# A change to a kernel

A Trainium2 kernel in Tile. Each change is traced through the code before it is run; then its result is given, and at the end why.

## The inputs

From the reference program:

~~~python
D_MODEL = 1024
BATCH = 1
SEQ = 1024
DEPTH = 1
CHUNK = 64
Q_BLOCK = 128
EPS = 1e-6
CONV_WIDTH = D_MODEL
CONV_KERNEL = 31
GLA_HEADS = 4
GLA_DK = D_MODEL // 2 // GLA_HEADS
GLA_DV = D_MODEL // GLA_HEADS
GLA_RANK = 16
GLA_GATE_NORM = 16.0
DIFF_HEADS = 8
DIFF_HD = D_MODEL // DIFF_HEADS // 2
DIFF_VD = 2 * DIFF_HD
FFN_HIDDEN = -(-8 * D_MODEL // (3 * 256)) * 256
IN_SPLITS = (
    CONV_WIDTH, CONV_WIDTH,
    GLA_HEADS * GLA_DK, GLA_HEADS * GLA_DK,
    GLA_HEADS * GLA_DV, GLA_HEADS * GLA_DV,
    GLA_RANK,
    DIFF_HEADS * 2 * DIFF_HD, DIFF_HEADS * 2 * DIFF_HD,
    DIFF_HEADS * DIFF_VD,
    D_MODEL, D_MODEL, D_MODEL,
)
IN_OFFSETS = tuple(sum(IN_SPLITS[:i + 1]) for i in range(len(IN_SPLITS) - 1))
IN_WIDTH = sum(IN_SPLITS)
kernel_name = 'hybrid_conv_gla_diffattn_streaming'
_first_inputs = setup_inputs
_narrow_inputs = setup_inputs
~~~

The reference program's inputs, by name, type and shape:

~~~text
x: float32 [1, 1024, 1024]
norm_mix_g: float32 [1, 1024]
w_in: float32 [1, 1024, 11280]
conv_dw: float32 [1, 31, 1024]
conv_ln_g: float32 [1, 1024]
conv_ln_b: float32 [1, 1024]
w_conv_out: float32 [1, 1024, 1024]
gla_wf_up: float32 [1, 16, 512]
gla_bf: float32 [1, 512]
gla_norm_g: float32 [1, 256]
diff_lq1: float32 [1, 64]
diff_lk1: float32 [1, 64]
diff_lq2: float32 [1, 64]
diff_lk2: float32 [1, 64]
diff_norm_g: float32 [1, 128]
w_out: float32 [1, 1024, 1024]
norm_ffn_g: float32 [1, 1024]
w_ffn_in: float32 [1, 1024, 5632]
w_ffn_out: float32 [1, 2816, 1024]
final_norm_g: float32 [1024]
~~~

## The kernel

This version passes the check below.

~~~python
from collections import deque
import concourse.bass as bass
import concourse.tile as tile
from concourse import mybir
F32 = mybir.dt.float32
F32R = mybir.dt.float32r
U8 = mybir.dt.uint8
AF = mybir.ActivationFunctionType
ALU = mybir.AluOpType
AX = mybir.AxisListType
PSUM = bass.MemoryType.PSUM
DRAM = bass.MemoryType.DRAM
P = 128
S = 1024
D = 1024
KT = D // P
NT = S // P
HALF = 512
TAPS = 31
NH = 4
DK = 128
DV = 256
ND = 8
FT = 22
EPS = 1e-6
NEG = -3.0e38
LAMBDA_INIT = 0.2
O_VAL, O_GATE = 0, 1024
O_GQ, O_GK, O_GV, O_OG, O_F = 2048, 2560, 3072, 4096, 5120
O_DQ = 5136
O_DK, O_DV = O_DQ + 1024, O_DQ + 2048
O_MC, O_MG, O_MD = O_DQ + 3072, O_DQ + 4096, O_DQ + 5120
P_DW, P_MIX, P_LNG, P_LNB, P_FFN, P_BF, P_GN, P_DN, P_LQ = 0, 248, 256, 264, 272, 280, 284, 286, 287
P_END = P_LQ + 256
def units():
    out = []
    for h in range(NH):
        out += [("A", h), ("CV", 2 * h), ("V", h), ("OG", h), ("CV", 2 * h + 1), ("MG", h)]
    for j in range(ND // 2):
        out += [("DV", j), ("QK", 2 * j), ("MD", j), ("QK", 2 * j + 1)]
    out += [("MC", u) for u in range(4)]
    out += [("PW", u) for u in range(4)]
    out += [("WO", u) for u in range(4)]
    for j in range(FT // 2):
        out += [("FG", j), ("FU", j)]
        if j:
            out.append(("FO", j - 1))
    out.append(("FO", FT // 2 - 1))
    return out
UNITS = units()
def body(nc, tc, I, out):
    x_d, w_d, wf_d, wfup_d, par_d, cst_d, msk_d, fng_d = I
    vec, act, pe, pool, sp = nc.vector, nc.scalar, nc.tensor, nc.gpsimd, nc.sync
    cpool = tc.alloc_tile_pool(name="cpool", bufs=1)
    big = tc.alloc_tile_pool(name="big", bufs=4)
    wp = tc.alloc_tile_pool(name="wp", bufs=2)
    dram = tc.alloc_tile_pool(name="dram", bufs=1, space=DRAM)
    ps = tc.alloc_tile_pool(name="ps", bufs=4, space=PSUM)
    yp = tc.alloc_tile_pool(name="yp", bufs=2)
    mix = tc.alloc_tile_pool(name="mix", bufs=1)
    y2 = lambda name: yp.tile([P, HALF], F32, tag="y2", name=name)
    cst = cpool.tile([P, 2 * P + 8], F32, name="cst")
    par = cpool.tile([P, P_END], F32, name="par")
    msk = cpool.tile([P, P], U8, name="msk")
    sm = cpool.tile([P, 32], F32, name="sm")
    sp.dma_start(cst, cst_d)
    sp.dma_start(par, par_d)
    ident = cst[:, 0:P]
    one = cst[:, 2 * P:2 * P + 1].broadcast_to([P, P])
    ones = cst[:, P:2 * P]
    mhalf = cpool.tile([P, 8], F32, name="mhalf")
    vec.memset(mhalf, -0.5)
    c_d = dram.tile([KT, P, S], F32, name="c_d")
    s_d = dram.tile([P, S], F32, name="s_d")
    y_d = dram.tile([KT, P, S], F32, name="y_d")
    g_d = dram.tile([KT, P, S], F32, name="g_d")
    def bank():
        return ps.tile([P, HALF], F32, tag="pb", name="pb", bufs=4)
    def bank2():
        return ps.tile([P, 2 * HALF], F32, tag="sc", name="sc", bufs=2)
    def f(ap):
        return ap.bitcast(F32)
    def hilo(hi, lo, src):
        act.copy(hi, src)
        vec.tensor_tensor(out=lo, in0=src, in1=f(hi), op=ALU.subtract)
    def mm3(o, ah, al, bh, bl, start, stop):
        pe.matmul(o, ah, bh, start=start, stop=False)
        pe.matmul(o, ah, bl, start=False, stop=False)
        pe.matmul(o, al, bh, start=False, stop=stop)
    def rstd(dst, ss, n, width):
        vec.tensor_scalar(out=dst, in0=ss, scalar1=1.0 / n, scalar2=EPS, op0=ALU.mult, op1=ALU.add)
        pool.tensor_tensor(out=dst, in0=dst, in1=mhalf[:, 0:width], op=ALU.pow)
    ready = deque()
    state = {"n": 0, "gen": None}
    def pieces(i):
        wh = wp.tile([P, 2048], F32R, tag="wh", name="wh")
        wl = wp.tile([P, 2048], F32R, tag="wl", name="wl")
        ready.append((wh, wl))
        for hf in range(2):
            raw = wp.tile([P, 1024], F32, tag="wr", name="wr")
            sp.dma_start(raw, w_d[i, hf])
            for q in range(2):
                sl = slice(hf * 1024 + q * 512, hf * 1024 + (q + 1) * 512)
                hilo(wh[:, sl], wl[:, sl], raw[:, q * 512:(q + 1) * 512])
                yield
    def wfinish():
        if state["gen"] is not None:
            for _ in state["gen"]:
                pass
            state["gen"] = None
    def wstart():
        if state["n"] < len(UNITS):
            state["gen"] = pieces(state["n"])
            state["n"] += 1
    def wpiece():
        if state["gen"] is not None and next(state["gen"], 0) == 0:
            state["gen"] = None
    def unit():
        wfinish()
        if not ready:
            wstart()
            wfinish()
        wh, wl = ready.popleft()
        wstart()
        return wh.rearrange("p (k c) -> p k c", k=KT), wl.rearrange("p (k c) -> p k c", k=KT)
    def transposed(src, hh, hl, half, gcol):
        for k in range(KT):
            pt = bank()
            for t in range(4):
                pe.transpose(pt[:, t * P:(t + 1) * P], src[t][:, k * P:(k + 1) * P], ident)
            g = par[:, gcol + k:gcol + k + 1]
            act.activation(hh[half][:, k, :], pt, AF.Copy, scale=g)
            vec.scalar_tensor_tensor(out=hl[half][:, k, :], in0=pt, scalar=g, in1=f(hh[half][:, k, :]),
                                     op0=ALU.mult, op1=ALU.subtract)
    def bigset(name):
        hh = [big.tile([P, KT, HALF], F32R, tag="big", name=f"{name}h{i}") for i in range(2)]
        hl = [big.tile([P, KT, HALF], F32R, tag="big", name=f"{name}l{i}") for i in range(2)]
        return hh, hl
    def proj_t(w, c, half, hh, hl):
        wh, wl = w
        o = bank()
        for k in range(KT):
            mm3(o, wh[:, k, c * P:(c + 1) * P], wl[:, k, c * P:(c + 1) * P],
                hh[half][:, k, :], hl[half][:, k, :], k == 0, k == KT - 1)
            if k in (2, 5):
                yield
        return o
    def proj_n(w, t, hh, hl):
        wh, wl = w
        o = bank()
        for i in range(2):
            half, tt = t // 4, slice((t + i) % 4 * P, ((t + i) % 4 + 1) * P)
            for k in range(KT):
                mm3(o[:, i * 256:(i + 1) * 256], hh[half][:, k, tt], hl[half][:, k, tt],
                    wh[:, k, :], wl[:, k, :], k == 0, k == KT - 1)
                if i * KT + k in (5, 10):
                    yield
        return o.rearrange("p (a b) -> p a b", a=2)
    def hs(half):
        return slice(half * HALF, (half + 1) * HALF)
    mskf = mix.tile([P, P], F32, tag="o4", name="mskf", bufs=2)
    sp.dma_start(mskf, msk_d)
    vec.tensor_copy(msk, mskf)
    q4 = lambda name="q4": mix.tile([P, S + 32], F32, tag="q4", name=name, bufs=10)
    hh, hl = bigset("h")
    wstart()
    wfinish()
    for half in range(2):
        xs = []
        for t in range(4):
            xt = q4("xt")[:, 0:D]
            sp.dma_start(xt, x_d[half * 4 + t])
            junk = mix.tile([P, S], F32, tag="e4", name="junk", bufs=2)
            act.activation(junk, xt, AF.Square, accum_out=sm[:, half * 4 + t:half * 4 + t + 1])
            xs.append(xt)
        r = sm[:, 8 + half * 4:12 + half * 4]
        rstd(r, sm[:, half * 4:half * 4 + 4], D, 4)
        for t in range(4):
            vec.tensor_scalar(out=xs[t], in0=xs[t], scalar1=r[:, t:t + 1], scalar2=None, op0=ALU.mult)
        transposed(xs, hh, hl, half, P_MIX)
    wf = mix.tile([P, KT, 16], F32, tag="h2", name="wf", bufs=10)
    wf3 = mix.tile([P, KT, 80], F32, tag="e4", name="wf3", bufs=2)
    wf3h = q4("wf3h")[:, 0:KT * 80].bitcast(F32R).rearrange("p (k c) -> p k c", k=KT)
    wf3l = q4("wf3l")[:, 0:KT * 80].bitcast(F32R).rearrange("p (k c) -> p k c", k=KT)
    wu3 = mix.tile([80, 512], F32, tag="h2", name="wu3", bufs=10)
    ws = q4("ws").bitcast(F32R)
    wu, sst = ws[0:80, 0:HALF], ws[:, HALF:2 * HALF]
    fl4 = q4("fl").bitcast(F32R)
    fl = [fl4[0:80, hs(i)] for i in range(2)]
    sp.dma_start(wf, wf_d)
    vec.memset(wf3, 0.0)
    vec.memset(wu3, 0.0)
    for j in range(3):
        pool.tensor_copy(wf3[:, :, 32 * j:32 * j + 16], wf)
        sp.dma_start(wu3[32 * j:32 * j + 16, :], wfup_d)
    hilo(wf3h, wf3l, wf3)
    act.copy(wu, wu3)
    vec.tensor_tensor(out=wu[64:80], in0=wu3[64:80], in1=f(wu[64:80]), op=ALU.subtract)
    for half in range(2):
        o = bank()[0:80, :]
        for k in range(KT):
            mm3(o, wf3h[:, k, :], wf3l[:, k, :], hh[half][:, k, :], hl[half][:, k, :], k == 0, k == KT - 1)
        act.copy(fl[half], o)
        vec.tensor_tensor(out=fl[half][32:48], in0=o[32:48], in1=f(fl[half][32:48]), op=ALU.subtract)
    lq = par[:, P_LQ:P_LQ + 256]
    lam = cpool.tile([P, 8], F32, name="lam")
    lt = cpool.tile([P, 128], F32, name="lt")
    for j in range(2):
        vec.tensor_tensor(out=lt[:, j * 64:(j + 1) * 64], in0=lq[:, j * 128:j * 128 + 64],
                          in1=lq[:, j * 128 + 64:j * 128 + 128], op=ALU.mult)
    vec.tensor_reduce(out=lam[:, 0:2], in_=lt.rearrange("p (a b) -> p a b", a=2), axis=AX.X, op=ALU.add)
    act.activation(lam[:, 2:4], lam[:, 0:2], AF.Exp)
    vec.tensor_tensor(out=lam[:, 4:5], in0=lam[:, 3:4], in1=lam[:, 2:3], op=ALU.subtract)
    vec.tensor_scalar(out=lam[:, 4:5], in0=lam[:, 4:5], scalar1=-LAMBDA_INIT, scalar2=None, op0=ALU.add)
    nlam = lam[:, 4:5]
    vec.tensor_scalar(out=lam[:, 5:6], in0=par[:, P_DN:P_DN + 1], scalar1=1.0 - LAMBDA_INIT, scalar2=None, op0=ALU.mult)
    dng = lam[:, 5:6]
    queues = {"conv": deque(), "comp": deque()}
    owed = {q: 0.0 for q in queues}
    rate = {"conv": 0.9, "comp": 0.5}
    ticks = [0]
    def step(name):
        q = queues[name]
        while q:
            try:
                next(q[0])
                return True
            except StopIteration:
                q.popleft()
        return False
    def tick():
        if ticks[0] % 3 == 0:
            wpiece()
        ticks[0] += 1
        for q in queues:
            owed[q] += rate[q]
            while owed[q] >= 1.0:
                owed[q] -= 1.0
                if not step(q):
                    owed[q] = 0.0
    def run(gen):
        for _ in gen:
            tick()
    def drain(q, left=0):
        while len(queues[q]) > left and step(q):
            pass
    csum = q4("csum")[:, 0:S]
    def conv_taps(ct, up, acc):
        for j in range(TAPS):
            w = par[:, P_DW + ct * TAPS + j:P_DW + ct * TAPS + j + 1]
            if j == 0:
                vec.tensor_scalar(out=acc, in0=up[:, j:j + S], scalar1=w, scalar2=None, op0=ALU.mult)
            else:
                vec.scalar_tensor_tensor(out=acc, in0=up[:, j:j + S], scalar=w, in1=acc, op0=ALU.mult, op1=ALU.add)
            yield
        sp.dma_start(c_d[ct], acc)
        if ct == 0:
            vec.tensor_copy(csum, acc)
        else:
            vec.tensor_tensor(out=csum, in0=csum, in1=acc, op=ALU.add)
        if ct == KT - 1:
            sp.dma_start(s_d, csum)
    def conv_unit(ct):
        w = unit()
        up, acc = q4("up"), q4("acc")
        vec.memset(up[:, 0:TAPS - 1], 0.0)
        for half in range(2):
            o = yield from proj_t(w, 1, half, hh, hl)
            sg = y2("sg")
            act.activation(sg, o, AF.Sigmoid)
            yield
            o = yield from proj_t(w, 0, half, hh, hl)
            vec.tensor_tensor(out=up[:, TAPS - 1 + half * HALF:TAPS - 1 + (half + 1) * HALF], in0=o, in1=sg, op=ALU.mult)
            yield
        queues["conv"].append(conv_taps(ct, up, acc[:, 0:S]))
    e4 = lambda name: mix.tile([P, S], F32, tag="e4", name=name, bufs=2)
    h2 = lambda name, dt=F32R: mix.tile([P, HALF], dt, tag="h2", name=name, bufs=10)
    G = {}
    def decay(h):
        t1, t2 = e4("t1"), e4("t2")
        b = par[:, P_BF + h:P_BF + h + 1]
        for half in range(2):
            o = bank()
            pe.matmul(o, wu[:, h * DK:(h + 1) * DK], fl[half], start=True, stop=True)
            act.activation(t1[:, hs(half)], o, AF.Abs, bias=b)
            vec.tensor_scalar(out=t2[:, hs(half)], in0=o, scalar1=b, scalar2=0.0, op0=ALU.add, op1=ALU.min)
        act.activation(t1, t1, AF.Exp, scale=-1.0)
        act.activation(t1, t1, AF.Ln, bias=1.0)
        vec.tensor_tensor(out=t2, in0=t2, in1=t1, op=ALU.subtract)
        v3 = lambda a: a.rearrange("p (n c) -> p n c", n=NT)
        for n in range(NT):
            vec.tensor_tensor_scan(out=v3(t1)[:, n, :], data0=one, data1=v3(t2)[:, n, :], initial=0.0,
                                   op0=ALU.mult, op1=ALU.add)
        dec = mix.tile([P, 16], F32, tag="dec", name="dec", bufs=2)
        act.activation(dec[:, 0:8], v3(t1)[:, :, 63], AF.Exp, scale=1.0 / 16)
        vec.tensor_tensor(out=v3(t2), in0=v3(t1), in1=v3(t1)[:, :, 63:64].broadcast_to([P, NT, P]), op=ALU.subtract)
        act.activation(dec[:, 8:16], v3(t2)[:, :, 127], AF.Exp, scale=1.0 / 16)
        act.activation(t1, t2, AF.Exp, scale=1.0 / 16)
        act.activation(t2, t2, AF.Exp, scale=-1.0 / 16)
        G[h] = {"ep": t1, "em": t2, "dec": dec}
    def gla_qk(h):
        w = unit()
        g = G[h]
        qh, ql, kh, kl = (q4(n).bitcast(F32R) for n in ("qh", "ql", "kh", "kl"))
        g["q"], g["k"], g["kn"] = (qh, ql), (kh, kl), []
        for half in range(2):
            o = yield from proj_t(w, 0, half, hh, hl)
            raw = h2("qraw", F32)
            vec.scalar_tensor_tensor(out=raw, in0=o, scalar=DK ** -0.5, in1=g["ep"][:, hs(half)], op0=ALU.mult, op1=ALU.mult)
            hilo(qh[:, hs(half)], ql[:, hs(half)], raw)
            yield
        for half in range(2):
            o = yield from proj_t(w, 1, half, hh, hl)
            raw = h2("kraw", F32)
            vec.tensor_tensor(out=raw, in0=o, in1=g["em"][:, hs(half)], op=ALU.mult)
            hilo(kh[:, hs(half)], kl[:, hs(half)], raw)
            pt = bank()
            for t in range(4):
                pe.transpose(pt[:, t * P:(t + 1) * P], raw[:, t * P:(t + 1) * P], ident)
            nh, nl = h2("knh"), h2("knl")
            hilo(nh, nl, pt)
            g["kn"].append((nh, nl))
            yield
    def gla_v(h):
        w = unit()
        vh = mix.tile([P, NT, DV], F32R, tag="v8", name="vh", bufs=3)
        vl = mix.tile([P, NT, DV], F32R, tag="v8", name="vl", bufs=3)
        G[h]["v"] = (vh, vl)
        for t in range(0, NT, 2):
            o = yield from proj_n(w, t, hh, hl)
            hilo(vh[:, t:t + 2, :], vl[:, t:t + 2, :], o)
            yield
        queues["comp"].append(gla_core(h))
    g4 = lambda name: mix.tile([P, S], F32, tag="g4", name=name, bufs=2)
    def gla_og(h):
        w = unit()
        G[h]["gate"] = [g4("gate"), g4("gate")]
        for c in range(2):
            for half in range(2):
                o = yield from proj_t(w, c, half, hh, hl)
                act.activation(G[h]["gate"][c][:, hs(half)], o, AF.Silu)
                yield
    def gla_mg(h):
        w = unit()
        for c in range(2):
            for half in range(2):
                o = yield from proj_t(w, c, half, hh, hl)
                sg = h2("sgm", F32)
                act.activation(sg, o, AF.Sigmoid)
                gt = G[h]["gate"][c][:, hs(half)]
                vec.tensor_tensor(out=gt, in0=gt, in1=sg, op=ALU.mult)
                G[h].setdefault("out", {})
                yield
        queues["comp"].append(gla_out(h))
    zs = q4("zs")
    z2, sf = zs[:, 0:HALF], [zs[:, HALF + i * DV:HALF + (i + 1) * DV] for i in range(2)]
    vec.memset(z2, 0.0)
    def gla_core(h):
        g = G[h]
        (qh, ql), (kh, kl), (vh, vl), dec = g["q"], g["k"], g["v"], g["dec"]
        on = []
        g["on"] = on
        sh, sl = sst[:, 0:DV], sst[:, DV:2 * DV]
        ss = mix.tile([P, 8], F32, tag="ss", name="ss", bufs=2)
        rs = mix.tile([P, 8], F32, tag="rs", name="rs", bufs=2)
        for grp in range(2):
            at = bank()
            for p in range(4):
                t = slice((grp * 4 + p) * P, (grp * 4 + p + 1) * P)
                mm3(at[:, p * P:(p + 1) * P], kh[:, t], kl[:, t], qh[:, t], ql[:, t], True, True)
            a3 = lambda a: a.rearrange("p (n c) -> p n c", n=4)
            vec.copy_predicated(a3(z2), msk.unsqueeze(1).broadcast_to([P, 4, P]), a3(at))
            ah, al = h2("ah"), h2("al")
            hilo(ah, al, z2)
            yield
            oo = bank2().rearrange("p (n v) -> p n v", n=4)
            nh, nl = g["kn"][grp]
            o4 = mix.tile([P, 4, DV], F32, tag="o4", name="o4", bufs=2)
            for p in range(4):
                pp = grp * 4 + p
                t = slice(pp * P, (pp + 1) * P)
                c = slice(p * P, (p + 1) * P)
                mm3(oo[:, p, :], ah[:, c], al[:, c], vh[:, pp, :], vl[:, pp, :], True, pp == 0)
                if pp:
                    mm3(oo[:, p, :], qh[:, t], ql[:, t], sh, sl, False, True)
                if pp < NT - 1:
                    u = bank()[:, 0:DV]
                    mm3(u, nh[:, c], nl[:, c], vh[:, pp, :], vl[:, pp, :], True, True)
                    ec = dec[:, pp:pp + 1]
                    el = dec[:, 8 + pp:9 + pp]
                    ecn = dec[:, pp + 1:pp + 2]
                    if pp == 0:
                        act.activation(sf[0], u, AF.Copy, scale=el)
                    else:
                        vec.scalar_tensor_tensor(out=sf[1], in0=sf[0], scalar=ec, in1=u, op0=ALU.mult, op1=ALU.add)
                        act.activation(sf[0], sf[1], AF.Copy, scale=el)
                    act.activation(sh, sf[0], AF.Copy, scale=ecn)
                    vec.scalar_tensor_tensor(out=sl, in0=sf[0], scalar=ecn, in1=f(sh), op0=ALU.mult, op1=ALU.subtract)
                yield
            for p in range(4):
                act.activation(o4[:, p, :], oo[:, p, :], AF.Square, accum_out=ss[:, grp * 4 + p:grp * 4 + p + 1])
            rstd(rs[:, grp * 4:grp * 4 + 4], ss[:, grp * 4:grp * 4 + 4], DV, 4)
            for p in range(4):
                act.activation(o4[:, p, :], oo[:, p, :], AF.Copy, scale=rs[:, grp * 4 + p:grp * 4 + p + 1])
            on.append(o4)
            yield
    def gla_out(h):
        g = G[h]
        for grp in range(2):
            o4 = g["on"][grp]
            for v in range(2):
                pt = bank()
                for p in range(4):
                    pe.transpose(pt[:, p * P:(p + 1) * P], o4[:, p, v * P:(v + 1) * P], ident)
                y = y2("y")
                vec.scalar_tensor_tensor(out=y, in0=pt, scalar=par[:, P_GN + v:P_GN + v + 1],
                                         in1=g["gate"][v][:, hs(grp)], op0=ALU.mult, op1=ALU.mult)
                sp.dma_start(y_d[2 * h + v, :, hs(grp)], y)
                yield
        del G[h]
    A = {}
    def diff_qk(h):
        w = unit()
        a = A.setdefault(h, {})
        q0, q1, k0, k1, kl = (q4(n).bitcast(F32R) for n in ("q0", "q1", "k0", "k1", "klo"))
        a.update(q=(q0, q1), k=(k0, k1), kl=kl)
        L, H = slice(0, 64), slice(64, 128)
        for half in range(2):
            c = hs(half)
            o = yield from proj_t(w, 0, half, hh, hl)
            raw = h2("qraw", F32)
            act.activation(raw, o, AF.Copy, scale=0.125)
            act.copy(q0[L, c], raw[L])
            act.copy(q1[H, c], raw[H])
            vec.tensor_tensor(out=q0[H, c], in0=raw[L], in1=f(q0[L, c]), op=ALU.subtract)
            vec.tensor_tensor(out=q1[L, c], in0=raw[H], in1=f(q1[H, c]), op=ALU.subtract)
            yield
        for half in range(2):
            c = hs(half)
            o = yield from proj_t(w, 1, half, hh, hl)
            act.copy(k0[L, c], o[L])
            act.copy(k1[H, c], o[H])
            act.copy(k0[H, c], o[L])
            act.copy(k1[L, c], o[H])
            vec.tensor_tensor(out=kl[L, c], in0=o[L], in1=f(k0[L, c]), op=ALU.subtract)
            vec.tensor_tensor(out=kl[H, c], in0=o[H], in1=f(k1[H, c]), op=ALU.subtract)
            yield
        queues["comp"].append(diff_core(h))
    def diff_v(j):
        w = unit()
        vs = [mix.tile([P, NT, 2, P], F32R, tag="v8", name="dv", bufs=3) for _ in range(2)]
        for i in range(2):
            A.setdefault(2 * j + i, {})["v"] = vs[i]
        for t in range(0, NT, 2):
            o = yield from proj_n(w, t, hh, hl)
            for i in range(2):
                hilo(vs[i][:, t:t + 2, 0, :], vs[i][:, t:t + 2, 1, :], o[:, :, i * P:(i + 1) * P])
            yield
    def diff_m(j):
        w = unit()
        for c in range(2):
            gt = g4("dgate")
            A.setdefault(2 * j + c, {})["gate"] = gt
            for half in range(2):
                o = yield from proj_t(w, c, half, hh, hl)
                act.activation(gt[:, hs(half)], o, AF.Sigmoid)
                yield
    def diff_core(h):
        a = A[h]
        osb = mix.tile([P, NT, P], F32, tag="o4", name="osb", bufs=2)
        ss = mix.tile([P, 8], F32, tag="ss", name="ss", bufs=2)
        rs = mix.tile([P, 8], F32, tag="rs", name="rs", bufs=2)
        r0 = mix.tile([P, 8], F32, tag="r0", name="r0", bufs=2)
        def softmax(qb):
            n = (qb + 1) * P
            t = slice(qb * P, (qb + 1) * P)
            st_ = mix.tile([P, 8], F32, tag="st", name="st", bufs=4)
            p0 = e4("p")
            if n <= HALF:
                s2 = bank2().rearrange("p (a b) -> p a b", a=2)
                sc = [s2[:, i, 0:n] for i in range(2)]
            else:
                sc = [bank2()[:, 0:n], bank2()[:, 0:n]]
            for i in range(2):
                L = slice(64 * i, 64 * i + 64)
                for b in range((n + HALF - 1) // HALF):
                    c = slice(b * HALF, min(n, (b + 1) * HALF))
                    pe.matmul(sc[i][:, c], a["q"][i][:, t], a["k"][i][:, c], start=True, stop=False)
                    pe.matmul(sc[i][:, c], a["q"][i][L, t], a["kl"][L, c], start=False, stop=True)
                if n > HALF:
                    vec.memset(sc[i][0:64, n - 64:n], NEG)
                    vec.tensor_reduce(out=st_[:, i:i + 1], in_=sc[i], axis=AX.X, op=ALU.max, negate=True)
            if n <= HALF:
                vec.memset(s2[0:64, :, n - 64:n], NEG)
                vec.tensor_reduce(out=st_[:, 0:2], in_=s2[:, :, 0:n], axis=AX.X, op=ALU.max, negate=True)
            for i in range(2):
                act.activation((p0[:, 0:n], sc[1])[i], sc[i], AF.Exp, bias=st_[:, i:i + 1],
                               accum_out=st_[:, 2 + i:3 + i])
            vec.reciprocal(st_[:, 4:6], st_[:, 2:4])
            vec.tensor_scalar(out=st_[:, 6:7], in0=st_[:, 2:3], scalar1=st_[:, 5:6], scalar2=nlam,
                              op0=ALU.mult, op1=ALU.mult)
            vec.scalar_tensor_tensor(out=p0[:, 0:n], in0=sc[1], scalar=st_[:, 6:7], in1=p0[:, 0:n],
                                     op0=ALU.mult, op1=ALU.add)
            return p0, st_
        def turn(qb, pd):
            nk = qb + 1
            parts = []
            for g0 in range(0, nk, 4):
                m = min(4, nk - g0)
                pt = bank()
                for i in range(m):
                    pe.transpose(pt[:, i * P:(i + 1) * P], pd[:, (g0 + i) * P:(g0 + i + 1) * P], ident)
                th, tl = h2("th"), h2("tl")
                hilo(th[:, 0:m * P], tl[:, 0:m * P], pt[:, 0:m * P])
                parts.append((th, tl))
            return parts
        def values(qb, parts, st_):
            ov = bank()
            nk = qb + 1
            for k in range(nk):
                th, tl = parts[k // 4]
                c = slice(k % 4 * P, (k % 4 + 1) * P)
                pe.matmul(ov[:, 0:2 * P], th[:, c], a["v"][:, k].rearrange("p a b -> p (a b)"), start=k == 0, stop=False)
                pe.matmul(ov[:, 0:P], tl[:, c], a["v"][:, k, 0, :], start=False, stop=k == nk - 1)
            r = st_[:, 4:5]
            act.activation(osb[:, qb, :], ov[:, 0:P], AF.Copy, scale=r)
            vec.scalar_tensor_tensor(out=osb[:, qb, :], in0=ov[:, P:2 * P], scalar=r, in1=osb[:, qb, :],
                                     op0=ALU.mult, op1=ALU.add)
            jk = mix.tile([P, P], F32, tag="jk", name="jk", bufs=1)
            act.activation(jk, osb[:, qb, :], AF.Square, accum_out=ss[:, qb:qb + 1])
        pend, parts = {}, {}
        for i in range(NT + 2):
            if i < NT:
                pend[i] = softmax(i)
                yield
            if 0 <= i - 1 < NT:
                parts[i - 1] = turn(i - 1, pend[i - 1][0])
                yield
            if 0 <= i - 2 < NT:
                values(i - 2, parts.pop(i - 2), pend.pop(i - 2)[1])
                yield
        rstd(rs, ss, P, 8)
        vec.tensor_tensor(out=osb, in0=osb, in1=rs.unsqueeze(2).broadcast_to([P, NT, P]), op=ALU.mult)
        for half in range(2):
            pt = bank()
            for t in range(4):
                pe.transpose(pt[:, t * P:(t + 1) * P], osb[:, half * 4 + t, :], ident)
            yg = y2("yg")
            sp.dma_start(yg, y_d[h, :, hs(half)])
            y = y2("y")
            vec.scalar_tensor_tensor(out=y, in0=pt, scalar=dng, in1=a["gate"][:, hs(half)], op0=ALU.mult, op1=ALU.mult)
            vec.tensor_tensor(out=y, in0=y, in1=yg, op=ALU.add)
            sp.dma_start(y_d[h, :, hs(half)], y)
            yield
        del A[h]
    def conv_gate(u):
        w = unit()
        for c in range(2):
            for half in range(2):
                o = yield from proj_t(w, c, half, hh, hl)
                sg = y2("sgc")
                act.activation(sg, o, AF.Sigmoid)
                sp.dma_start(g_d[2 * u + c, :, hs(half)], sg)
                yield
    def conv_norm(cs):
        csum = y4("csum")
        sp.dma_start(csum, s_d)
        for ct in range(KT):
            c = y4("c")
            sp.dma_start(c, c_d[ct])
            cs.append(c)
        mean = bank2()
        for half in range(2):
            pe.matmul(mean[:, hs(half)], ones, csum[:, hs(half)], start=True, stop=True)
        yield
        var = y4("var")
        for ct in range(KT):
            vec.tensor_tensor(out=cs[ct], in0=cs[ct], in1=mean, op=ALU.subtract)
            if ct == 0:
                act.activation(var, cs[ct], AF.Square)
            else:
                sq = y4("sq")
                act.activation(sq, cs[ct], AF.Square)
                vec.tensor_tensor(out=var, in0=var, in1=sq, op=ALU.add)
            yield
        vs = bank()
        for t in range(NT):
            pe.matmul(vs[:, t:t + 1], var[:, t * P:(t + 1) * P], ones[:, 0:1], start=True, stop=True)
        rs = tail.tile([P, 8], F32, tag="rs", name="rs")
        rstd(rs, vs[:, 0:8], 1, 8)
        yield
        rb = bank2()
        for t in range(NT):
            pe.matmul(rb[:, t * P:(t + 1) * P], rs[:, t:t + 1].broadcast_to([P, P]), ident, start=True, stop=True)
        yield
        for ct in range(KT):
            vec.tensor_tensor(out=cs[ct], in0=cs[ct], in1=rb, op=ALU.mult)
            act.activation(cs[ct], cs[ct], AF.Silu, bias=par[:, P_LNB + ct:P_LNB + ct + 1],
                           scale=par[:, P_LNG + ct:P_LNG + ct + 1])
            yield
    mixing = {"A": gla_qk, "V": gla_v, "OG": gla_og, "MG": gla_mg, "CV": conv_unit,
              "QK": diff_qk, "DV": diff_v, "MD": diff_m, "MC": conv_gate}
    for kind, i in UNITS:
        if kind not in mixing:
            break
        if kind == "A":
            decay(i)
        if kind == "DV" and i == 0:
            drain("conv")
            rate["comp"] = 1.2
        if kind in ("DV", "MD", "QK"):
            drain("comp", 1)
        if kind == "MC" and i == 2:
            drain("comp")
            mix.release()
            tail = tc.alloc_tile_pool(name="tail", bufs=1)
            y4 = lambda name, dt=F32: tail.tile([P, S], dt, tag="y4", name=name, bufs=16)
            t2 = lambda name: tail.tile([P, HALF], F32, tag="t2", name=name, bufs=4)
            x2 = tail.tile([P, NT, D], F32, tag="x2", name="x2")
            us = []
            queues["comp"].append(conv_norm(us))
            rate["comp"] = 1.5
        run(mixing[kind](i))
    drain("comp")
    uh, ul = bigset("u")
    for half in range(2):
        for ct in range(KT):
            hilo(uh[half][:, ct, :], ul[half][:, ct, :], us[ct][:, hs(half)])
    yt = []
    def pointwise(u):
        w = unit()
        yt.extend([(y4("yh", F32R), y4("yl", F32R)) for _ in range(2)])
        for half in range(2):
            for c in range(2):
                k = 2 * u + c
                yh, yl = yt[k]
                sg, yb = t2("sg"), t2("yb")
                sp.dma_start(sg, g_d[k, :, hs(half)])
                sp.dma_start(yb, y_d[k, :, hs(half)])
                o = yield from proj_t(w, c, half, uh, ul)
                vec.tensor_tensor(out=sg, in0=o, in1=sg, op=ALU.mult)
                vec.tensor_tensor(out=yb, in0=yb, in1=sg, op=ALU.add)
                hilo(yh[:, hs(half)], yl[:, hs(half)], yb)
                yield
    for u in range(4):
        run(pointwise(u))
    for t in range(NT):
        sp.dma_start(x2[:, t, :], x_d[t])
    def out_proj(u):
        wh, wl = unit()
        for t in range(0, NT, 2):
            o = bank()
            for i in range(2):
                tt = slice((t + i) * P, (t + i + 1) * P)
                for k in range(KT):
                    mm3(o[:, i * 256:(i + 1) * 256], yt[k][0][:, tt], yt[k][1][:, tt], wh[:, k, :], wl[:, k, :],
                        k == 0, k == KT - 1)
                    if i * KT + k in (5, 10):
                        yield
            xx = x2[:, t:t + 2, u * 256:(u + 1) * 256]
            vec.tensor_tensor(out=xx, in0=xx, in1=o.rearrange("p (a b) -> p a b", a=2), op=ALU.add)
            yield
    for u in range(4):
        run(out_proj(u))
    fh, fl_ = bigset("f")
    for half in range(2):
        xs = []
        for t in range(4):
            tt = half * 4 + t
            xn = y4("xn")
            ssc, rc = sm[:, 16 + tt:17 + tt], sm[:, 24 + tt:25 + tt]
            act.activation(xn, x2[:, tt, :], AF.Square, accum_out=ssc)
            rstd(rc, ssc, D, 1)
            vec.tensor_scalar(out=xn, in0=x2[:, tt, :], scalar1=rc, scalar2=None, op0=ALU.mult)
            xs.append(xn)
        transposed(xs, fh, fl_, half, P_FFN)
    fng = y4("fng")
    sp.dma_start(fng, fng_d)
    last = FT // 2 - 1
    mids = {}
    def ffn_in(j, m):
        wg = unit()
        wfinish()
        wu_ = unit()
        m.extend([(y4("mh", F32R), y4("ml", F32R)) for _ in range(2)])
        for half in range(2):
            for c in range(2):
                mh, ml = m[c]
                o = yield from proj_t(wg, c, half, fh, fl_)
                sg = t2("sg")
                act.activation(sg, o, AF.Silu)
                yield
                o = yield from proj_t(wu_, c, half, fh, fl_)
                vec.tensor_tensor(out=sg, in0=o, in1=sg, op=ALU.mult)
                hilo(mh[:, hs(half)], ml[:, hs(half)], sg)
                yield
    def ffn_out(j, m):
        wh, wl = unit()
        wh = wh.rearrange("p k c -> p (k c)").rearrange("p (f n) -> p f n", f=2)
        wl = wl.rearrange("p k c -> p (k c)").rearrange("p (f n) -> p f n", f=2)
        for t in range(NT):
            tt = slice(t * P, (t + 1) * P)
            for half in range(2):
                o = bank()
                for c in range(2):
                    mm3(o, m[c][0][:, tt], m[c][1][:, tt], wh[:, c, hs(half)], wl[:, c, hs(half)], c == 0, c == 1)
                xx = x2[:, t, hs(half)]
                vec.tensor_tensor(out=xx, in0=xx, in1=o, op=ALU.add)
            if j == last:
                xx = x2[:, t, :]
                xn = y4("xn")
                ssc, rc = sm[:, t:t + 1], sm[:, 8 + t:9 + t]
                act.activation(xn, xx, AF.Square, accum_out=ssc)
                rstd(rc, ssc, D, 1)
                vec.scalar_tensor_tensor(out=xn, in0=xx, scalar=rc, in1=fng, op0=ALU.mult, op1=ALU.mult)
                sp.dma_start(out[t], xn)
            yield
    for kind, j in [u for u in UNITS if u[0] in ("FG", "FO")]:
        if kind == "FG":
            mids[j] = []
            run(ffn_in(j, mids[j]))
        else:
            run(ffn_out(j, mids.pop(j)))
    for p in (tail, yp, ps, dram, wp, big, cpool):
        p.release()
def _arrays(inputs):
    import numpy as np
    a = {k: np.asarray(v) for k, v in inputs.items()}
    w_in, w_pw, w_out = a["w_in"][0], a["w_conv_out"][0], a["w_out"][0]
    w_fi, w_fo = a["w_ffn_in"][0], a["w_ffn_out"][0]
    def ktiles(w, cols):
        return np.concatenate([w[:, c:c + n].reshape(KT, P, n) for c, n in cols], axis=2).transpose(1, 0, 2)
    w = np.empty((len(UNITS), 2, P, 1024), np.float32)
    for i, (kind, j) in enumerate(UNITS):
        if kind == "FO":
            w[i] = w_fo[j * 256:(j + 1) * 256].reshape(2, P, 1024)
            continue
        pair = {"A": (O_GQ, O_GK), "CV": (O_VAL, O_GATE), "QK": (O_DQ, O_DK)}
        wide = {"V": O_GV, "OG": O_OG, "MG": O_MG, "DV": O_DV, "MD": O_MD, "MC": O_MC}
        if kind in pair:
            u = ktiles(w_in, [(o + j * P, P) for o in pair[kind]])
        elif kind in wide:
            u = ktiles(w_in, [(wide[kind] + j * 256, 256)])
        elif kind in ("FG", "FU"):
            u = ktiles(w_fi, [((kind == "FU") * FT * P + j * 256, 256)])
        else:
            u = ktiles(w_pw if kind == "PW" else w_out, [(j * 256, 256)])
        w[i] = u.reshape(P, 2, 1024).transpose(1, 0, 2)
    def chan(v):
        return v.reshape(-1, P).T
    dw = a["conv_dw"][0].T.reshape(KT, P, TAPS).transpose(1, 0, 2).reshape(P, KT * TAPS)
    lq = np.concatenate([a[n][0] for n in ("diff_lq1", "diff_lk1", "diff_lq2", "diff_lk2")])
    par = np.concatenate([dw] + [chan(a[n][0]) for n in ("norm_mix_g", "conv_ln_g", "conv_ln_b", "norm_ffn_g",
                                                         "gla_bf", "gla_norm_g", "diff_norm_g")]
                         + [np.broadcast_to(lq, (P, 256))], axis=1)
    cst = np.concatenate([np.eye(P, dtype=np.float32), np.full((P, P), 1.0 / D, np.float32), np.ones((P, 8), np.float32)], axis=1)
    msk = np.triu(np.ones((P, P), np.float32))
    arrays = {
        "x_dram": a["x"].reshape(NT, P, D),
        "w_dram": w,
        "wf_dram": w_in[:, O_F:O_F + 16].reshape(KT, P, 16).transpose(1, 0, 2),
        "wfup_dram": a["gla_wf_up"][0],
        "par_dram": par,
        "cst_dram": cst,
        "msk_dram": msk,
        "fng_dram": np.broadcast_to(a["final_norm_g"], (P, D)),
    }
    return {k: np.ascontiguousarray(v) for k, v in arrays.items()}
def _program(arrays):
    import concourse.bacc as bacc
    nc = bacc.Bacc("TRN2", target_bir_lowering=False, num_devices=1, dynamic_dma_scratch_size=1024)
    ins = [nc.dram_tensor(n, v.shape, mybir.dt.from_np(v.dtype), kind="ExternalInput").ap() for n, v in arrays.items()]
    out = nc.dram_tensor("out_0_dram", (NT, P, D), F32, kind="ExternalOutput").ap()
    with tile.TileContext(nc) as tc:
        body(nc, tc, ins, out)
    return nc
def kernel(**inputs):
    from concourse.bass_utils import run_bass_kernel_spmd
    arrays = _arrays(inputs)
    nc = _program(arrays)
    r = run_bass_kernel_spmd(nc, [arrays], core_ids=[0])
    return r.results[0]["out_0_dram"].reshape(1, S, D)
~~~

## The check

Each version is built for the chip and then run in the instruction-level simulator with its race detector on. The run must end, and the outputs must be finite and agree with the reference within bounds. A version can fail by a data race, a semaphore race, a deadlock, NaN or inf, wrong values, a read of memory that it has not written, or a refusal by the build. The simulator fills memory that was never written with NaN and refuses most reads of bytes that still belong to an earlier tile. Tile gives a tile its slot at its first write; tiles of one tag take their slots in the order in which the code first writes them, while other ready work may be reordered; a deadlock over slots is found when the kernel is built. The race detector takes semaphore waits and drains, with what follows from them, as order. Queue order serves between TensorE's matmuls and transposes, except in the row-tile case below; on another engine it does not order a compute instruction's write after an earlier compute instruction's read, whatever the distance. It also counts as data races, when nothing orders them, two engines on one PSUM bank and 32-partition quadrant, reads included; two matmuls from different row tiles of one tiling mode into one bank and quadrant; and two Pool instructions in which different Q7 cores both read or both write the same 16 partitions, the cores being counted from each operand's start partition. A wait on an engine's compute instruction covers its earlier compute instructions. Most reads of SBUF or PSUM bytes last written under another tensor's name are refused, padding included.

## Change 1, to the kernel above

~~~diff
--- before.py
+++ after.py
@@ -37,7 +37,10 @@
     for h in range(NH):
         out += [("A", h), ("CV", 2 * h), ("V", h), ("OG", h), ("CV", 2 * h + 1), ("MG", h)]
     for j in range(ND // 2):
-        out += [("DV", j), ("QK", 2 * j), ("MD", j), ("QK", 2 * j + 1)]
+        if j < ND // 2 - 1:
+            out += [("DV", j), ("QK", 2 * j), ("MD", j), ("QK", 2 * j + 1)]
+        else:
+            out += [("DV", j), ("QK", 2 * j), ("QK", 2 * j + 1), ("MD", j)]
     out += [("MC", u) for u in range(4)]
     out += [("PW", u) for u in range(4)]
     out += [("WO", u) for u in range(4)]
@@ -48,6 +51,7 @@
     out.append(("FO", FT // 2 - 1))
     return out
 UNITS = units()
+RATT, RCONV, RGLA, RLN = 1.4, 0.88, 0.6, 1.0
 def body(nc, tc, I, out):
     x_d, w_d, wf_d, wfup_d, par_d, cst_d, msk_d, fng_d = I
     vec, act, pe, pool, sp = nc.vector, nc.scalar, nc.tensor, nc.gpsimd, nc.sync
@@ -132,6 +136,7 @@
             act.activation(hh[half][:, k, :], pt, AF.Copy, scale=g)
             vec.scalar_tensor_tensor(out=hl[half][:, k, :], in0=pt, scalar=g, in1=f(hh[half][:, k, :]),
                                      op0=ALU.mult, op1=ALU.subtract)
+            yield
     def bigset(name):
         hh = [big.tile([P, KT, HALF], F32R, tag="big", name=f"{name}h{i}") for i in range(2)]
         hl = [big.tile([P, KT, HALF], F32R, tag="big", name=f"{name}l{i}") for i in range(2)]
@@ -177,7 +182,8 @@
         rstd(r, sm[:, half * 4:half * 4 + 4], D, 4)
         for t in range(4):
             vec.tensor_scalar(out=xs[t], in0=xs[t], scalar1=r[:, t:t + 1], scalar2=None, op0=ALU.mult)
-        transposed(xs, hh, hl, half, P_MIX)
+        for _ in transposed(xs, hh, hl, half, P_MIX):
+            pass
     wf = mix.tile([P, KT, 16], F32, tag="h2", name="wf", bufs=10)
     wf3 = mix.tile([P, KT, 80], F32, tag="e4", name="wf3", bufs=2)
     wf3h = q4("wf3h")[:, 0:KT * 80].bitcast(F32R).rearrange("p (k c) -> p k c", k=KT)
@@ -217,7 +223,7 @@
     dng = lam[:, 5:6]
     queues = {"conv": deque(), "comp": deque()}
     owed = {q: 0.0 for q in queues}
-    rate = {"conv": 0.9, "comp": 0.5}
+    rate = {"conv": RCONV, "comp": RGLA}
     ticks = [0]
     def step(name):
         q = queues[name]
@@ -229,7 +235,7 @@
                 q.popleft()
         return False
     def tick():
-        if ticks[0] % 3 == 0:
+        if ticks[0] % 2 == 0:
             wpiece()
         ticks[0] += 1
         for q in queues:
@@ -314,13 +320,18 @@
             raw = h2("kraw", F32)
             vec.tensor_tensor(out=raw, in0=o, in1=g["em"][:, hs(half)], op=ALU.mult)
             hilo(kh[:, hs(half)], kl[:, hs(half)], raw)
-            pt = bank()
-            for t in range(4):
-                pe.transpose(pt[:, t * P:(t + 1) * P], raw[:, t * P:(t + 1) * P], ident)
-            nh, nl = h2("knh"), h2("knl")
-            hilo(nh, nl, pt)
-            g["kn"].append((nh, nl))
-            yield
+            queues["comp"].append(gla_kn(g, raw))
+            yield
+    def gla_kn(g, raw):
+        yield
+        yield
+        pt = bank()
+        for t in range(4):
+            pe.transpose(pt[:, t * P:(t + 1) * P], raw[:, t * P:(t + 1) * P], ident)
+        nh, nl = h2("knh"), h2("knl")
+        hilo(nh, nl, pt)
+        g["kn"].append((nh, nl))
+        yield
     def gla_v(h):
         w = unit()
         vh = mix.tile([P, NT, DV], F32R, tag="v8", name="vh", bufs=3)
@@ -363,6 +374,8 @@
         sh, sl = sst[:, 0:DV], sst[:, DV:2 * DV]
         ss = mix.tile([P, 8], F32, tag="ss", name="ss", bufs=2)
         rs = mix.tile([P, 8], F32, tag="rs", name="rs", bufs=2)
+        yield
+        atts = []
         for grp in range(2):
             at = bank()
             for p in range(4):
@@ -372,7 +385,11 @@
             vec.copy_predicated(a3(z2), msk.unsqueeze(1).broadcast_to([P, 4, P]), a3(at))
             ah, al = h2("ah"), h2("al")
             hilo(ah, al, z2)
-            yield
+            atts.append((ah, al))
+            yield
+            yield
+        for grp in range(2):
+            ah, al = atts[grp]
             oo = bank2().rearrange("p (n v) -> p n v", n=4)
             nh, nl = g["kn"][grp]
             o4 = mix.tile([P, 4, DV], F32, tag="o4", name="o4", bufs=2)
@@ -397,6 +414,7 @@
                     act.activation(sh, sf[0], AF.Copy, scale=ecn)
                     vec.scalar_tensor_tensor(out=sl, in0=sf[0], scalar=ecn, in1=f(sh), op0=ALU.mult, op1=ALU.subtract)
                 yield
+                yield
             for p in range(4):
                 act.activation(o4[:, p, :], oo[:, p, :], AF.Square, accum_out=ss[:, grp * 4 + p:grp * 4 + p + 1])
             rstd(rs[:, grp * 4:grp * 4 + 4], ss[:, grp * 4:grp * 4 + 4], DV, 4)
@@ -465,6 +483,7 @@
                 o = yield from proj_t(w, c, half, hh, hl)
                 act.activation(gt[:, hs(half)], o, AF.Sigmoid)
                 yield
+            A[2 * j + c]["done"] = True
     def diff_core(h):
         a = A[h]
         osb = mix.tile([P, NT, P], F32, tag="o4", name="osb", bufs=2)
@@ -528,19 +547,30 @@
                                      op0=ALU.mult, op1=ALU.add)
             jk = mix.tile([P, P], F32, tag="jk", name="jk", bufs=1)
             act.activation(jk, osb[:, qb, :], AF.Square, accum_out=ss[:, qb:qb + 1])
+        yield
+        yield
         pend, parts = {}, {}
         for i in range(NT + 2):
             if i < NT:
                 pend[i] = softmax(i)
+                for _ in range(1 if i < 4 else 2):
+                    yield
+            if 0 <= i - 2 < NT:
+                values(i - 2, parts.pop(i - 2), pend.pop(i - 2)[1])
+                yield
+            if i >= NT:
                 yield
             if 0 <= i - 1 < NT:
                 parts[i - 1] = turn(i - 1, pend[i - 1][0])
                 yield
-            if 0 <= i - 2 < NT:
-                values(i - 2, parts.pop(i - 2), pend.pop(i - 2)[1])
-                yield
         rstd(rs, ss, P, 8)
+        for _ in range(3):
+            yield
         vec.tensor_tensor(out=osb, in0=osb, in1=rs.unsqueeze(2).broadcast_to([P, NT, P]), op=ALU.mult)
+        yield
+        yield
+        while "done" not in a:
+            yield
         for half in range(2):
             pt = bank()
             for t in range(4):
@@ -583,12 +613,15 @@
                 act.activation(sq, cs[ct], AF.Square)
                 vec.tensor_tensor(out=var, in0=var, in1=sq, op=ALU.add)
             yield
+        for _ in range(4):
+            yield
         vs = bank()
         for t in range(NT):
             pe.matmul(vs[:, t:t + 1], var[:, t * P:(t + 1) * P], ones[:, 0:1], start=True, stop=True)
         rs = tail.tile([P, 8], F32, tag="rs", name="rs")
         rstd(rs, vs[:, 0:8], 1, 8)
-        yield
+        for _ in range(4):
+            yield
         rb = bank2()
         for t in range(NT):
             pe.matmul(rb[:, t * P:(t + 1) * P], rs[:, t:t + 1].broadcast_to([P, P]), ident, start=True, stop=True)
@@ -607,8 +640,8 @@
             decay(i)
         if kind == "DV" and i == 0:
             drain("conv")
-            rate["comp"] = 1.2
-        if kind in ("DV", "MD", "QK"):
+            rate["comp"] = RATT
+        if kind in ("DV", "QK") or (kind == "MD" and i < ND // 2 - 1):
             drain("comp", 1)
         if kind == "MC" and i == 2:
             drain("comp")
@@ -619,7 +652,7 @@
             x2 = tail.tile([P, NT, D], F32, tag="x2", name="x2")
             us = []
             queues["comp"].append(conv_norm(us))
-            rate["comp"] = 1.5
+            rate["comp"] = RLN
         run(mixing[kind](i))
     drain("comp")
     uh, ul = bigset("u")
@@ -659,11 +692,11 @@
                         yield
             xx = x2[:, t:t + 2, u * 256:(u + 1) * 256]
             vec.tensor_tensor(out=xx, in0=xx, in1=o.rearrange("p (a b) -> p a b", a=2), op=ALU.add)
-            yield
-    for u in range(4):
-        run(out_proj(u))
+            if u == 3 and t in (2, 6):
+                queues["comp"].append(ffn_norm(t // 4))
+            yield
     fh, fl_ = bigset("f")
-    for half in range(2):
+    def ffn_norm(half):
         xs = []
         for t in range(4):
             tt = half * 4 + t
@@ -673,7 +706,12 @@
             rstd(rc, ssc, D, 1)
             vec.tensor_scalar(out=xn, in0=x2[:, tt, :], scalar1=rc, scalar2=None, op0=ALU.mult)
             xs.append(xn)
-        transposed(xs, fh, fl_, half, P_FFN)
+            if t % 2:
+                yield
+        yield from transposed(xs, fh, fl_, half, P_FFN)
+    rate["comp"] = 2.0
+    for u in range(4):
+        run(out_proj(u))
     fng = y4("fng")
     sp.dma_start(fng, fng_d)
     last = FT // 2 - 1
@@ -684,6 +722,8 @@
         wu_ = unit()
         m.extend([(y4("mh", F32R), y4("ml", F32R)) for _ in range(2)])
         for half in range(2):
+            if j == 0:
+                drain("comp", 1 - half)
             for c in range(2):
                 mh, ml = m[c]
                 o = yield from proj_t(wg, c, half, fh, fl_)
~~~

### Trace

1. The diff, in order.
- `units()`: the last diff group becomes DV3, QK6, QK7, MD3; host packing and the kernel share `UNITS`.
- Rates: conv 0.88, GLA 0.6, attention 1.4, layer norm 1.0. `wpiece` runs every 2 ticks.
- `transposed` becomes a generator that yields per k. The first caller loops over it.
- `gla_kn`: transposes of `kraw` (tag h2, one pb bank) move to the comp queue.
- `gla_core`: both attention groups are computed first (four h2 tiles), with more yields.
- `diff_m` sets `done`. `diff_core` reorders values before turn and spins on `done`.
- `conv_norm`: more yields.
- MD3 no longer drains comp.
- `ffn_norm` is queued from `out_proj` at u == 3, t in (2, 6): tags y4 (16 slots), pb (4 banks), big. Rate becomes 2.0.
- `ffn_in`, j == 0: drains comp to 1, then to 0.

2. UNITS. Weight packing enumerates `UNITS`, and `run(mixing[kind](i))` walks the same list, so prefetch order and consumption agree. MD3 reads `A[6]` and `A[7]`, created by DV3. The new order stays consistent.

3. `gla_kn`. Could `g["kn"]` be short when `gla_core` reads it? Both `gla_kn` generators are appended in `gla_qk`, and `queues["comp"].append(gla_core(h))` follows at the end of V. The queue is FIFO, so both pairs exist, in order. Tag h2 peaks in core at 4 (kn) + 4 (att) = 8, plus a transient tile, against 10. At 12 ticks a unit, kn takes 6 steps, core 23 and out 4, so 33 per head against 72 × 0.6 = 43. The `kraw` tiles of the next head come after the previous core's att tiles are used up. No overflow there.

4. q4 in the GLA phase (10 slots): ws, fl, csum and zs are persistent (4), up/acc are 2, and qh, ql, kh, kl are 4. Core starts at tick 36 of a head; kh and kl have their last read at core step 4, about tick 43, and qh at step 21, about tick 71. The next head's qh is written after tick 74, and its kh after tick 80. CV(2h+1) writes `up` at tick 48, when 4 + 2 + 2 are live. CV(2h+2) writes `up` at tick 84, while the previous taps run to about tick 96, so that `up` is an eleventh tile. What frees a slot is taps on Vector, which write no tile that waits on this `up`, so it is a stall without a cycle. At the old rate of 0.9 the taps ended near 95, the same picture.

5. Attention order. softmax(i), values(i-2), turn(i-1): e4 holds p(i) and p(i-1), 2 of 2 slots. `st` holds 3 of 4. h2 holds at most four th/tl tiles plus a raw tile, since `parts.pop(i - 2)` now precedes the new turn. Each softmax uses at most both sc tiles and finishes with them in its own step. All fit.

6. The spin on `done`. Can a drain spin for ever? Before QK7 `drain("comp", 1)` finishes core(5), whose flag MD2 set, and leaves core(6). MD3 has no drain, so core(6) can spin in ticks only until `A[2 * j + c]["done"] = True`. The full drain at MC 2 follows MD3. For g4 (2 slots), core(5) was finished before QK7, so MD3's gates have slots. The spin always ends.

7. `conv_norm`: the added yields separate complete steps. `mean` and `rb` are two sc tiles, `vs` is written and read within one step. Nothing is read early.

8. `ffn_norm` data. At u == 3, t == 2 the x2 rows 0..3 have had all four column blocks added, and at t == 6 rows 4..7 have. `fh` and `fl_` take big slots at first write, after the u set's last reads in `pointwise`. The values are right.

9. `ffn_norm` slots. y4 has 16 slots. `pointwise` extends `yt` by two pairs for each of four units: 2 × 2 × 4 = 16 tiles. Every one of them is read in `out_proj` at every t, through `yt[k][0][:, tt]` and `yt[k][1][:, tt]`, the last time at u = 3, t = 6. So all 16 slots are held until those matmuls. Who frees a slot for `xn = y4("xn")` in `ffn_norm(0)`?

10. Run the ticks. After t = 2 of u = 3 the generator is queued and the tick pays 2 steps: xn 0 and 1, then xn 2 and 3, as `if t % 2: yield` divides them. Next `out_proj` takes `o = bank()` for t = 4 and writes it. At its yield (count 5), transposes k = 0, 1 are emitted with two pb tiles `pt`. At count 10, k = 2, 3 follow, and at the end of t = 4, k = 4, 5. Only then does `out_proj` resume with the `o = bank()` of t = 6.

11. Is that only a stall, as in step 4? The blocked instruction is `act.activation(xn, x2[:, tt, :], AF.Square, ...)`, and other ready work may pass it. The matmuls of t = 4 may run, since their `o` precedes `pt` in tag pb. The matmuls of t = 6, however, first write a later pb tile than the six `pt` tiles. Tiles of one tag are first written in code order, so `o` of t = 6 comes after `pt` of k = 0.

12. That `pt` is first written by `pe.transpose(pt[...], src[t][...], ident)`, where `src[0]` is xn 0. The ring is: xn 0 needs a y4 slot; a y4 slot needs the last reads of a `yt` tile, in the t = 6 matmuls; those need the t = 6 `o` in pb; that must follow `pt` of k = 0; `pt` needs xn 0. Having four pb banks does not help, because the order and not the count binds.

13. Could some y4 slot be free? `us`, `csum`, `var` and `sq` also came from y4, but with 16 `yt` tiles written every slot belongs to `yt`. A `yt` tile is released after all its accessors, and tile (k, hi) is read with `tt` of rows 6 and 7 for every k. In the earlier version `ffn_norm`'s code ran after the whole of `out_proj`, so the `yt` readers preceded xn in code. The ring does not open.

14. Remaining places. In `ffn_in`, `drain("comp", 1 - half)` runs in j = 0 before the reads of fh[half]; ffn_norm(0) and (1) are FIFO, so fh would be complete. `sm` columns 16 to 31 are disjoint from other uses. No further fault shows.

15. Weighing: steps 9 to 13 give a cycle that holds on every schedule permitted by the tag order, and it is met when the schedule is built, before any value is computed. No race or wrong value competes with it. The forecast is a deadlock over the y4 and pb slots, found at build.

Verdict before the run: it deadlocks (chance of passing: 5 in 100).

### Result

The version deadlocked.

~~~text
DeadlockException: Deadlock detected!
Tile wr_12737 (needed by I-12738, InstDMACopy from kernel.py::105) is waiting for a slot of tag 'wr' (without tag= or offset=, a tile's tag is its name) of pool 'wp' (bufs=2); all of that tag's slots are held by wr_12709, wr_12715.
Tile wh_12707 (needed by I-12711, InstTensorCopy from kernel.py::88) is waiting for a slot of tag 'wh' (without tag= or offset=, a tile's tag is its name) of pool 'wp' (bufs=2); all of that tag's slots are held by wh_12200, wh_12414.
Tile xn_12507 (needed by I-12508, InstActivation from kernel.py::705) is waiting for a slot of tag 'y4' of pool 'tail' (bufs=16); all of that tag's slots are held by yh_11141, yh_11143, yh_11291, yh_11293, yh_11441, yh_11443, yh_11591, yh_11593, yl_11142, yl_11144, yl_11292, yl_11294, yl_11442, yl_11444, yl_11592, yl_11594.
If the tiles on a line above must be live at the same time, raise bufs= for their tag or give some of them another tag.
  line 820, in kernel: nc = _program(arrays)
  line 814, in _program: with tile.TileContext(nc) as tc:
~~~

## Trying a fix

Steps 9 to 13 found this fault. In the message, `xn_12507` (I-12508) is xn 0 of `ffn_norm(0)`; its 16 `y4` holders, `yh_11141` to `yl_11594`, are the `yt` set. The `wr_12737` and `wh_12707` waits follow. `ffn_norm(0)` needs storage outside `y4`.

~~~diff
--- before.py
+++ after.py
@@ -699,7 +699,8 @@
     def ffn_norm(half):
         xs = []
+        xb = None if half else big.tile([P, 4, D], F32, tag="big", name="xb")
         for t in range(4):
             tt = half * 4 + t
-            xn = y4("xn")
+            xn = y4("xn") if half else xb[:, t, :]
             ssc, rc = sm[:, 16 + tt:17 + tt], sm[:, 24 + tt:25 + tt]
             act.activation(xn, x2[:, tt, :], AF.Square, accum_out=ssc)
~~~

`xb` is 16 KiB, the size of a `big` slot, so no space is added. First writes are `xb`, two half-0 tiles, then two half-1 tiles: the fifth waits only for the earlier transposes of `xb`. `ffn_norm(1)` is queued after the last `yt` reads, so its `y4` tiles are safe. What remains is a second fault in the reordered phases, a race or a further slot cycle, that the deadlock hid; a pass is more likely. Chance of passing: 86 in 100.

The patched version passed the check.

The run confirms that moving the half-0 `xn` tiles into `xb` cures the fault; the patched version was not run on a chip. Both queue points stay, and the fifth `big` tile now waits for the release of `xb`. "`ffn_norm(0)` needs storage outside `y4`" is too strong: queueing it after t == 6 would also put it behind the `yt` reads in the code. That the `wr` and `wh` waits follow is likely, not shown.

## Why change 1 failed

The rule is the check's: tiles of one tag are first written in code order, so a tile whose first write is held up, by a missing slot or by missing data, holds back every later tile of its tag. Here `xn` waits for a `y4` slot, `pt` waits for `xn`, and the `o` of t = 6, whose matmuls read the `yt` tiles for the last time, comes after `pt` in `pb`. Before the change `xn` used the same tag, but its code ran after all of `out_proj`, behind the last `yt` reads.

On a chip. The build stops while the instructions are being ordered, so no program exists and nothing reaches a chip.

The trace in hindsight. Steps 9 to 13 decided it, and they hold when recounted. The `pb` link of step 12 rests on the stated tag order, since the message prints no `pb` line.

The doubts closed in steps 3 to 7 concern code that the patched version keeps, and it passed with that code. Step 14's `drain("comp", 1 - half)` was first simulated in that run, and it passed too, with the half-0 `xn` tiles in `big`. No second fault showed.

To carry over. When work is moved earlier into a loop that still reads a full tag's tiles, check whether its new tile needs a slot those later reads free, and whether the order of another shared tag, or a data dependence, puts those reads behind the moved work.
